# A change to a kernel

A Trainium2 kernel in raw Bass. Each change is traced through the code before it is run; then its result is given, and at the end why.

## The inputs

From the reference program:

~~~python
D_MODEL = 1024
BATCH = 1
SEQ = 512
DEPTH = 1
DEC_BATCH = 8
DEC_SEQ = 8
PAST_LEN = 4096
PAGE_SIZE = 128
N_META = 16
MLA_HEADS = 8
MLA_NOPE = 64
MLA_ROPE = 32
MLA_V = 64
MLA_KV_LORA = 256
MLA_Q_LORA = 768
MLA_SCALE = (MLA_NOPE + MLA_ROPE) ** -0.5
DSA_HEADS = 8
DSA_HEAD_DIM = 64
DSA_SCALE = DSA_HEAD_DIM ** -0.5
IDX_HEADS = 8
IDX_DIM = 64
TOPK_MAX = 256
D_FF = 2816
CONV_W = 3
ROPE_THETA = 10000.0
EPS = 1e-6
Q_BLOCK = 128
NEG_INF = -1e30
MIX_SIZES = (MLA_Q_LORA, MLA_KV_LORA, MLA_ROPE,
             DSA_HEADS * DSA_HEAD_DIM, DSA_HEADS * DSA_HEAD_DIM, DSA_HEADS * DSA_HEAD_DIM,
             IDX_HEADS * IDX_DIM, IDX_DIM, IDX_HEADS, D_MODEL, D_MODEL)
D_IN = (MLA_Q_LORA + MLA_KV_LORA + MLA_ROPE + 3 * DSA_HEADS * DSA_HEAD_DIM
        + IDX_HEADS * IDX_DIM + IDX_DIM + IDX_HEADS + 2 * D_MODEL)
kernel_name = 'mla_dsa_gated_hybrid_step'
~~~

The reference program's inputs, by name, type and shape:

~~~text
x_prompt: float32 [1, 512, 1024]
x_sample: float32 [8, 8, 1024]
cache_mla_ckv: float32 [1, 320, 128, 256]
cache_mla_kpe: float32 [1, 320, 128, 32]
cache_dsa_k: float32 [1, 320, 128, 8, 64]
cache_dsa_v: float32 [1, 320, 128, 8, 64]
cache_idx_k: float32 [1, 320, 128, 64]
state_ffn_conv: float32 [1, 8, 2, 2816]
page_table: int32 [8, 32]
meta_tokens: float32 [16, 1024]
norm1_g: float32 [1, 1024]
w_in: float32 [1, 1024, 5224]
g_q: float32 [1, 768]
g_kv: float32 [1, 256]
w_uq: float32 [1, 768, 8, 96]
w_uk: float32 [1, 256, 8, 64]
w_uv: float32 [1, 256, 8, 64]
w_br_a: float32 [1, 512, 1024]
w_br_b: float32 [1, 512, 1024]
w_o: float32 [1, 1024, 1024]
norm2_g: float32 [1, 1024]
w_ffn_g: float32 [1, 1024, 2816]
w_ffn_u: float32 [1, 1024, 2816]
ffn_conv_w: float32 [1, 3, 2816]
ffn_conv_b: float32 [1, 2816]
w_ffn_d: float32 [1, 2816, 1024]
final_g: float32 [1024]
~~~

## The kernel

This version passes the check below. Parts that the changes do not touch are left out, as marked.

~~~python
from contextlib import ExitStack
import numpy as np
import concourse.bass as bass
import concourse.mybir as mybir
F32 = mybir.dt.float32
I32 = mybir.dt.int32
U32 = mybir.dt.uint32
ACT = mybir.ActivationFunctionType
ALU = mybir.AluOpType
AX = mybir.AxisListType
D = 1024
KD = D // 128
NP = 528
# ... lines 14 to 16 left out
NS = NB * NT
H = 8
# ... lines 19 to 25 left out
NEG = -1e30
TAKEN = -3e38
DUMMY = 3e38
MLA_SCALE = 96.0 ** -0.5
DSA_SCALE = 64.0 ** -0.5
TOPK_P = 132
TOPK_S = 256
NTILE = 5
TW = [128, 128, 128, 128, 80]
NCOL = 592
LAST = 576
# ... lines 37 to 56 left out
class Signals:
# ... lines 58 to 60 left out
        self.last = Last()
    def sem(self, signal):
        name = SHARED.get(signal, signal)
        if name not in self.sems:
            self.sems[name] = self.ctx.enter_context(self.nc.semaphore(name))
        return self.sems[name]
    def tick(self, signal, *key, by=1):
        name = SHARED.get(signal, signal)
        self.count[name] = self.count.get(name, 0) + by
        assert (signal, *key) not in self.now or not key, (signal, key)
        self.now[(signal, *key)] = self.count[name]
        self.last.sem, self.last.value = self.sem(signal), self.count[name]
        return by
    def upto(self, signal, *key):
        return 1 if self.values is None else self.values[(signal, *key)]
# ... lines 76 to 82 left out
        self.mem, self.at, self.end = mem, start, end
    def take(self, *shape, dtype=F32):
        n = int(np.prod(shape))
        assert self.at + n <= self.end, ("SBUF", shape, self.at + n - self.end)
        v = self.mem[:, self.at:self.at + n]
        self.at += n
        if dtype is not F32:
            v = v.bitcast(dtype)
        if len(shape) == 2:
            v = v.rearrange("p (a b) -> p a b", a=shape[0])
        elif len(shape) == 3:
            v = v.rearrange("p (a b c) -> p a b c", a=shape[0], b=shape[1])
        elif len(shape) == 4:
            v = v.rearrange("p (a b c d) -> p a b c d", a=shape[0], b=shape[1], c=shape[2])
        return v
def token_cols(m):
    return slice(128 * m, 128 * m + TW[m])
def trunk(nc, I, O, scratch, events):
    ctx = ExitStack()
    with ctx:
        S = Signals(nc, ctx, events)
        sem, tick, upto, same, last = S.sem, S.tick, S.upto, S.same, S.last
        mem = ctx.enter_context(nc.sbuf_tensor("mem", [128, 53200], F32))
        PS = ctx.enter_context(nc.psum_tensor("PS", [128, 8, 512], F32))
        K = Region(mem, 0, 31000)
# ... lines 108 to 116 left out
        w_i = K.take(5, 8)
# ... lines 118 to 123 left out
        qT, kT, vm = K.take(H, NCOL), K.take(H, NP), K.take(5, 512)
        lent_end = K.at
        qiT, kiT = K.take(4, NCOL), K.take(NCOL)
        qb_at = K.at
        qbT, kbT, vb = K.take(4, NCOL), K.take(4, NCOL), K.take(5, 512)
# ... lines 129 to 156 left out
        ROW = HALF + NT
        pick_scores = mem[:, picks_at:picks_at + ROW]
# ... lines 159 to 171 stand in the diff
        top8_p = P.take(8)
        rows_at = P.at
        rows = P.take(5, 1024)
        q_wide = P.take(2, 512)
        prod_at = P.at
        prod = P.take(1024)
        v_sums = prod[:, 512:1024]
        dots_k = P.take(16, 64)
        sel_at = P.at
        p_sel = P.take(2, 64, 8)
        p_new = P.take(8, 64)
        s_sel = P.take(H, TOPK_S + NS)
        page, phys, hit = picked_up, picked_at, picked_at_up
        row_no = mem[:, picks_at + ROW:picks_at + ROW + 128].bitcast(U32).rearrange("p (a b) -> p a b", a=2)
        wide_tri = mem[:, tables_at:tables_at + 640]
        head_max, head_sum = P.take(8), P.take(8)
# ... lines 188 to 191 left out
        slots = [C2.take(2048) for _ in range(4)]
        slots[3:3] = [mem[:, vb_at:vb_at + 2048]]
        slots += [C.take(2048) for _ in range(3)]
# ... lines 195 to 197 left out
        row_scores = [C.take(ROW) for _ in range(2)]
# ... lines 199 to 255 left out
        banks, before = {}, {}
# ... lines 257 to 303 left out
        def load_x(sp, m):
            dst = x_all[:, m, :]
            if m == 0:
                sp.dma_start(dst[0:NM], I["meta_tokens"]).then_inc(sem(f"x_in{m}"), tick(f"x_in{m}", by=16))
# ... lines 308 to 324 left out
        def load_w(sp, name):
            w = I["w_in"][0].rearrange("(k p) n -> p k n", p=128)
            dst = w_view(name)
# ... lines 328 to 350 left out
        def act_unit(act, u):
# ... lines 352 to 355 left out
            act.wait_ge(sem("product"), upto("product", *u))
# ... lines 357 to 360 left out
            elif kind == "cq":
# ... lines 362 to 364 left out
                act.activation(junk[r, 768:1024], PS[r, b[1], 256:512], ACT.Square,
                                      accum_out=small[r, 32 + 2 * m:33 + 2 * m]).then_inc(
# ... lines 367 to 391 left out
        def act_turn(act, key):
# ... lines 393 to 395 left out
            cols = token_cols(m)
# ... lines 397 to 399 left out
            if kind in ("qi", "qb", "kb") and j == 0:
                dst = {"qi": qiT, "qb": qbT, "kb": kbT}[kind]
# ... lines 402 to 444 left out
            dve.wait_ge(sem("product"), upto("product", *u))
# ... lines 446 to 517 left out
        def pe_unit(pe, u):
# ... lines 519 to 527 left out
            cols = token_cols(m) if kind not in ("kn", "kl", "ql", "wt", "gt") else None
# ... lines 529 to 569 left out
            elif kind == "vm":
                pe.wait_ge(sem("wuv_in"), upto("wuv_in", 0))
                cols = token_cols(m) if m < 4 else slice(LAST, LAST + 16)
# ... lines 573 to 582 left out
            ins.then_inc(sem("product"), tick("product", *u))
# ... lines 584 to 611 left out
            eng.wait_ge(sem("product"), upto("product", "gt", len(gate_tiles) - 1))
# ... lines 613 to 620 left out
        def pe_sturn(pe, key, srcs, width, right=None):
# ... lines 622 to 624 left out
            bank = PS[:, sturn_bank(key), :].rearrange("p (a n) -> p a n", n=width)
# ... lines 626 to 657 left out
        def pe_index(pe):
# ... lines 659 to 673 left out
            def weigh(n):
                b, g = n
                no = index_steps.index(n)
                pe.wait_ge(sem("relued"), upto("relued", n))
                if no == 1:
                    pe.wait_ge(sem("index_new_out"), upto("index_new_out"))
                for part in range(2):
                    src = relu_i[:, 2 * (no % 2) + part, :].rearrange("p (q k) -> p q k", q=4)
                    for u in range(2):
                        for rt, r in enumerate((LO, HI)):
                            out = PS[64 * u:64 * u + 64, 4 + 2 * rt + g, 256 * part:256 * part + 256]
                            ins = pe.matmul(out.rearrange("p (q k) -> p q k", q=4), wb[r, 64 * b:64 * b + 64],
                                            src[r, :, 64 * u:64 * u + 64], start=b == 0 and part == 0,
                                            stop=b == NB - 1, skip_group_check=True)
                ins.then_inc(sem("weighed"), tick("weighed", n))
# ... lines 689 to 791 left out
            sp.dma_start(scratch["qT"], flat(qT)[0:96]).then_inc(sem("heads_stored"), tick("heads_stored", by=16))
            sp.wait_ge(sem("unit_act"), upto("unit_act", "kl", 0))
            sp.dma_start(scratch["kT"], flat(kT)[0:96]).then_inc(sem("heads_stored"), tick("heads_stored", by=16))
# ... lines 795 to 828 left out
        def pe_latent(pe):
            phase_a_done(pe)
            def turn(b, k):
                n = 4 * b + k
                pe.wait_ge(sem(f"ckv_in{n % 8}"), upto(f"ckv_in{n % 8}", n))
                slot = raw_slot(n).rearrange("p (j c) -> p j c", j=8)
                for u in range(2):
                    for f in range(2):
                        pe_sturn(pe, ("c", b, k, u, f),
                                 [slot[:, 4 * u + q, 128 * f:128 * f + 128] for q in range(4)], 128)
# ... lines 839 to 912 left out
            def close(b):
                pe.wait_ge(sem("fold_ready"), upto("fold_ready"))
                pe.wait_ge(sem("o_rows_out"), upto("o_rows_out", b))
                pe_sturn(pe, ("o", b), [o_rows[:, 128 * f:128 * f + 128] for f in range(2)], 64, right=fold)
# ... lines 917 to 928 left out
        def act_latent(act):
            phase_a_done(act)
            def exp(b):
                row = row_scores[b % 2]
                act.wait_ge(sem("neg_max"), upto("neg_max", b))
                act.activation(row, row, ACT.Exp, bias=col[:, b % 2, 0:1], accum_out=col[:, b % 2, 1:2]).then_inc(
                    sem("exped"), tick("exped", b))
# ... lines 936 to 940 left out
            def dots(b):
# ... lines 942 to 966 left out
                if b == NB - 1:
                    act.dma_start(vb[:, 0:4, :], O["new_v_p"][0, 0, 0:512].rearrange("(m p) h d -> p m (h d)", p=128)
                                  ).then_inc(sem("vb_back"), tick("vb_back", by=16))
                    act.dma_start(flat(qT)[0:96], scratch["qT"]).then_inc(sem("heads_back"), tick("heads_back", by=16))
# ... lines 971 to 974 left out
            def outputs(b):
# ... lines 976 to 981 left out
                st = col[:, b % 2, :]
                act.activation(st[:, 5:7], st[:, 0:4:2], ACT.Exp, bias=st[:, 4:5], scale=-1.0).then_inc(
                    sem("halves_exped"), tick("halves_exped", b))
            def close(b):
                act.wait_ge(sem("o_lat_done"), upto("o_lat_done", b))
                act.wait_ge(sem("sum_inverse"), upto("sum_inverse", b))
                act.activation(o_rows, PS[:, 2, 0:KVL], ACT.Copy, scale=col[:, b % 2, 10:11]).then_inc(
                    sem("o_rows_out"), tick("o_rows_out", b))
                act_sturn(act, ("o", b), o_lat[:, :, 64 * b:64 * b + 64],
                          PS[:, sturn_bank(("o", b)), 0:128].rearrange("p (a n) -> p a n", a=2))
# ... lines 992 to 997 left out
            act.copy(oT_s, PS[:, 0, 0:256].rearrange("p (a n) -> p a n", a=4)).then_inc(
# ... lines 999 to 1004 left out
        def pick(dve, link, step):
            r, k = divmod(step, 3)
            top = picked_at[:, 8 * r:8 * r + 8]
            if k == 0:
                link(dve.max(top, pick_scores))
            elif k == 1:
                dve.max_index(picked[:, 8 * r:8 * r + 8], top, pick_scores)
            else:
                link(dve.match_replace(pick_scores, top, pick_scores, TAKEN))
                same(("picks_done",), ("chain_dve",))
        FINDS = NPG + 3 + NT
        def find_rows(dve, link, i):
# ... lines 1017 to 1038 left out
            elif i == NPG + 1:
                dve.scalar_tensor_tensor(out=phys[q], in0=phys[q], scalar=float(PAGE), in1=off_f[q],
                                                op0=ALU.mult, op1=ALU.add).then_inc(
# ... lines 1042 to 1053 left out
        def dve_latent(dve, link):
            phase_a_done(dve)
            dve.memset(flat3(qpe_z), 0.0).then_inc(sem("zeroed"), tick("zeroed"))
            dve.tensor_tensor(fold, ident[:, 0:64], ident[:, 64:128], ALU.add).then_inc(
                sem("fold_ready"), tick("fold_ready"))
            def top(b):
                st = col[:, b % 2, :]
                dve.wait_ge(sem("swapped"), upto("swapped", b))
                link(dve.tensor_copy(st[:, 2:4], PS[:, 3, 0:2]))
                dve.tensor_tensor(st[:, 4:5], st[:, 0:1], st[:, 2:3], ALU.min).then_inc(
                    sem("top_ready"), tick("top_ready", b))
            def divide(b):
                st = col[:, b % 2, :]
# ... lines 1067 to 1071 left out
                dve.tensor_tensor(st[:, 10:11], st[:, 9:10], st[:, 5:6], ALU.mult).then_inc(
                    sem("sum_inverse"), tick("sum_inverse", b))
            scored_so_far = 0
            for b in range(NB):
# ... lines 1076 to 1089 left out
                dve.memset(row[NS:128, HALF:ROW], NEG)
                dve.scalar_tensor_tensor(out=row[0:64, HALF:ROW], in0=PS[0:64, 0, 0:NT],
                                                scalar=MLA_SCALE, in1=causal8[0:64], op0=ALU.mult, op1=ALU.add).then_inc(
                    sem("new_scored"), tick("new_scored", b))
                dve.wait_ge(last.sem, last.value)
# ... lines 1095 to 1097 left out
                    sem("neg_max"), tick("neg_max", b))
            top(NB - 1)
# ... lines 1100 to 1139 stand in the diff
            eng.wait_ge(sem("o_s_done"), upto("o_s_done", 0))
            eng.wait_ge(sem("o_s_out"), upto("o_s_out", 0))
# ... lines 1142 to 1166 stand in the diff
                    pe.wait_ge(sem("pturn_out"), upto("pturn_out", pturns[n - 3]))
                bank = PS[:, 4 + n % 2, :]
                at = 0
                for src in srcs:
                    k, w = src.shape
                    ins = pe.transpose(bank[0:w, at:at + k], src, ident[0:k, 0:k])
                    at += k
                ins.then_inc(sem("pturned"), tick("pturned", t))
            def tiles_of(m):
                return [(128 * k, 128) for k in range(min(m + 1, 4))] + ([(512, 16)] if m == 4 else [])
# ... lines 1177 to 1191 stand in the diff
                if kind == "b" and m == 4:
# ... lines 1193 to 1206 stand in the diff
                    pe.wait_ge(sem("o_b_out"), upto("o_b_out", g - 1))
                for p in range(4):
                    ins = pe.transpose(PS[:, 3, 128 * p:128 * p + 128], v_sums[:, 128 * p:128 * p + 128], ident)
                ins.then_inc(sem("v_turned"), tick("v_turned", g))
            def weigh_rows(x):
                q = x[0]
                g, i = q // 4, q % 4
                if q == 0:
                    for last_one in [x for x in groups_p if x[1] == 4][-2:]:
                        group_read(pe, last_one)
# ... lines 1217 to 1224 left out
                ins.then_inc(sem("v_used"), tick("v_used", q))
                if i == 0 and g:
# ... lines 1227 to 1233 stand in the diff
            act.wait_ge(sem("heads_stored"), upto("heads_stored"))
            act.dma_start(flat(kT)[0:96], scratch["kT"]).then_inc(sem("heads_back"), tick("heads_back", by=16))
            act.dma_start(mem[:, lent_end:qb_at], scratch["qi"]).then_inc(sem("qi_back"), tick("qi_back", by=16))
# ... lines 1237 to 1305 stand in the diff
                w, n = QW[g[1]], step_no[g]
# ... lines 1307 to 1312 stand in the diff
                dve.wait_ge(sem("v_turned"), upto("v_turned", g))
                dve.wait_ge(sem("o_new_out"), upto("o_new_out"))
                c = slice(4 * g, 4 * g + 4)
                for par in range(2):
                    r = slice(64 * par, 64 * par + 64)
                    ins = dve.tensor_tensor(oT_b[r, :, 512 + 4 * g:516 + 4 * g],
                                            PS[r, 3, :].rearrange("p (q n) -> p n q", q=4)[:, par:par + 103:34, :],
                                            prod[r, 0:512].rearrange("p (a b q) -> p b a q", a=4, b=2)[:, par, :, c],
                                            ALU.add)
# ... lines 1322 to 1354 stand in the diff
                else:
# ... lines 1356 to 1387 stand in the diff
        def score_rows(dve, q):
            dve.wait_ge(sem(f"rows_in{q % 5}"), upto(f"rows_in{q % 5}", "k", q))
            dve.wait_ge(sem(f"q_wide_in{q % 2}"), upto(f"q_wide_in{q % 2}", q))
            dve.wait_ge(last.sem, last.value)
# ... lines 1392 to 1394 left out
            dve.wait_ge(last.sem, last.value)
            dve.tensor_reduce(dots_k[:, :, q], rows[:, q % 5, :].rearrange("p (a d) -> p a d", d=64), AX.X, ALU.add).then_inc(
                sem("k_scored"), tick("k_scored", q))
        def sp_prompt(sp):
            phase_c_done(sp)
            wait_stored(sp, "vb")
            sp.dma_start(vb_last[0:16], O["new_v_p"][0, 0, 512:528].rearrange("l h d -> l (h d)")).then_inc(
                sem("vb_last_in"), tick("vb_last_in", by=16))
            sp.dma_start(wi_last[0:16], w_i[NS:NS + 16, 4, :]).then_inc(
                sem("wi_last_in"), tick("wi_last_in", by=16))
# ... lines 1405 to 1418 left out
        def pe_sparse(pe):
            for h in range(H):
                par = slice(64 * (h % 2), 64 * (h % 2) + 64)
# ... lines 1422 to 1447 left out
        def act_sparse(act):
            act.wait_ge(sem("sel_shifted"), upto("sel_shifted"))
            act.activation(s_sel[0:NS], s_sel[0:NS], ACT.Exp).then_inc(sem("sel_exped"), tick("sel_exped"))
# ... lines 1451 to 1456 left out
            act.copy(p_new[0:NS], PS[0:NS, 2, :].rearrange("p (h q) -> p h q", h=H)).then_inc(
# ... lines 1458 to 1460 left out
            act.copy(prod[:, 0:512], PS[:, 7, :]).then_inc(sem("o_new_out"), tick("o_new_out"))
        def dve_sparse(dve, link):
            q = slice(0, NS)
            dve.wait_ge(sem("new_dots"), upto("new_dots"))
            bias = new_bias[q].rearrange("p a b -> p (a b)").unsqueeze(1).to_broadcast([NS, 4, NS])
# ... lines 1466 to 1486 left out
        mix_no = {x: i for i, x in enumerate(mix_units)}
# ... lines 1488 to 1492 left out
        piece_no = {x: i for i, x in enumerate(pieces)}
        def piece_slot(x):
            return w_slots[:, piece_no[x] % 6, :]
        def x_rows(m):
            if m == 0:
                return [(slice(0, NM), None), (slice(NM, 128), slice(0, 128 - NM))]
            if m < 4:
                return [(slice(0, 128), slice(128 * m - NM, 128 * m + 128 - NM))]
            return [(slice(NS, NS + 16), slice(512 - NM, 512))]
# ... lines 1502 to 1509 left out
                sem(f"gates_in{i % 4}"), tick(f"gates_in{i % 4}", u, by=16))
        def sp_merge(sp):
# ... lines 1512 to 1524 stand in the diff
                    sem("w_out_in"), tick("w_out_in", by=16))
            for m in range(NTILE):
                for part, src in x_rows(m):
                    rows_in = I["meta_tokens"] if src is None else I["x_prompt"][0, src, :]
# ... lines 1529 to 1541 left out
            for i, x in enumerate(pieces):
# ... lines 1543 to 1546 left out
                if x[0] == "up":
                    kind, p = x[1]
                    src = I["w_ffn_" + kind][0].rearrange("(k p) n -> p k n", p=128)[:, :, 256 * p:256 * p + 256]
                    dst = piece_slot(x).rearrange("p (k n) -> p k n", k=KD)
                else:
# ... lines 1552 to 1555 left out
                    dst = piece_slot(x)[:, 0:512 * k].rearrange("p (k n) -> p k n", k=k)
                sp.dma_start(dst, src).then_inc(sem(f"piece_in{i % 6}"), tick(f"piece_in{i % 6}", x, by=16))
# ... lines 1558 to 1562 left out
            sp.dma_start(O["new_conv_s"][0].rearrange("b j f -> (b j) f"), conv_out[0:16]).then_inc(
                sem("final_store"), tick("final_store", by=16))
            sp.dma_start(O["new_conv_p"][0, 0], conv_out[16:18]).then_inc(
                sem("final_store"), tick("final_store", by=16))
            for m in range(NTILE):
                sp.wait_ge(sem("y_ready"), upto("y_ready", m))
                for part, dst in x_rows(m):
                    if dst is not None:
                        sp.dma_start(O["y_prompt"][0, dst, :], x2[part, m, :]).then_inc(
                            sem("final_store"), tick("final_store", by=16))
                if m == 4:
                    sp.dma_start(O["y_sample"].rearrange("b t d -> (b t) d"), x2[0:NS, m, :]).then_inc(
                        sem("final_store"), tick("final_store", by=16))
            sp.wait_ge(sem("final_store"), upto("final_store"))
# ... lines 1577 to 1586 stand in the diff
                if i >= 3:
                    pe.wait_ge(sem("mixed"), upto("mixed", *mix_units[i - 3]))
                w = branch_w[ft // 4][j][:, :, 128 * (ft % 4):128 * (ft % 4) + 128]
                for bank, c in zip(mix_banks(i), (slice(0, UP_A), slice(UP_A, NCOL))):
                    for k in range(4):
# ... lines 1592 to 1599 stand in the diff
                pe.wait_ge(sem("x_normed"), upto("x_normed", m))
# ... lines 1601 to 1687 left out
        def act_merge(act):
            for m in range(NTILE):
# ... lines 1690 to 1692 left out
                act.activation(x_norm[0:TW[m], m % 2, :], x2[0:TW[m], m, :], ACT.Square,
                                      accum_out=small[0:TW[m], m:m + 1]).then_inc(
# ... lines 1695 to 1697 left out
            act.copy(conv_w, PS[:, 6, 0:88]).then_inc(sem("conv_w_out"), tick("conv_w_out"))
            for f in range(NF + 1):
                if f < NF:
# ... lines 1701 to 1710 left out
                    act.copy(cs[:, :, 0:2], PS[:, 6, 0:16].rearrange("p (b j) -> p b j", b=NB)).then_inc(
# ... lines 1712 to 1717 left out
                    act.copy(cp[:, 514:530], PS[:, b + 2, 576 - UP_A:UP_B]).then_inc(
                        sem("conv_in_ready"), tick("conv_in_ready", f))
                    act.wait_ge(last.sem, last.value)
# ... lines 1721 to 1723 left out
                    act.copy(last_two[:, s2, 16:18], cp[:, 528:530]).then_inc(sem("last_two_ready"), tick("last_two_ready", f))
# ... lines 1725 to 1729 left out
                if f:
                    act.wait_ge(sem("conv_turned"), upto("conv_turned", f - 1))
                    act.copy(conv_out[0:18, 128 * (f - 1):128 * f], PS[0:18, 7, 0:128]).then_inc(
                        sem("conv_turned_out"), tick("conv_turned_out", f - 1))
            for m in range(NTILE):
                act.wait_ge(sem("y_summed"), upto("y_summed", 1, m))
                act.activation(flat(conv_sig)[0:TW[m], 0:D], x2[0:TW[m], m, :], ACT.Square,
                                      accum_out=small[0:TW[m], m:m + 1]).then_inc(
# ... lines 1738 to 1748 left out
        def mix(dve, link, ft, j):
# ... lines 1750 to 1754 left out
            to = g if j else o
# ... lines 1756 to 1843 left out
        def _(sp):
# ... lines 1845 to 1870 left out
                sp.wait_ge(sem("product"), upto("product", last, 4))
# ... lines 1872 to 1877 left out
        def _(gp):
# ... lines 1879 to 1919 left out
        def _(act):
# ... lines 1921 to 1941 left out
        def _(dve):
# ... lines 1943 to 1987 left out
        def _(pe):
            pe.wait_ge(sem("ident_in"), upto("ident_in"))
            def turn(key, srcs, name="turned"):
                if turn_before[key]:
                    p = turn_before[key]
                    pe.wait_ge(sem("h_ready"), upto("h_ready", p)) if p[0] == "h" else pe.wait_ge(sem("turned_act"), upto("turned_act", *p))
                bank = PS[:, turn_bank[key], :].rearrange("p (a n) -> p a n", a=4)
                for i, s in enumerate(srcs):
                    n, w = s.shape
                    ins = pe.transpose(bank[0:w, i, 0:n], s, ident[0:n, 0:n])
                ins.then_inc(sem(name), tick(name, *(key if name == "turned" else (key,))))
# ... lines 1999 to 2041 left out
    def link(ins):
        ins.then_inc(S.sem("chain_dve"), S.tick("chain_dve"))
        eng.wait_ge(S.last.sem, S.last.value)
# ... lines 2045 to 2053 left out
_OUTS = {
# ... lines 2055 to 2085 left out
def build(nc, arrays, events):
    I = {n: nc.dram_tensor("in_" + n, a.shape, mybir.dt.from_np(a.dtype), kind="ExternalInput").ap()
         for n, a in arrays.items()}
    O = {n: nc.dram_tensor("out_" + n, s, F32, kind="ExternalOutput").ap() for n, s in _OUTS.items()}
# ... lines 2090 to 2101 left out
~~~

## The check

Each version is built for the chip and then run in the instruction-level simulator with its race detector on. The run must end, and the outputs must be finite and agree with the reference within bounds. A version can fail by a data race, a semaphore race, a deadlock, NaN or inf, wrong values, a read of memory that it has not written, or a refusal by the build. The simulator fills memory that was never written with NaN and refuses most reads of bytes that still belong to an earlier tile. The race detector takes semaphore waits and drains, with what follows from them, as order. Queue order serves between TensorE's matmuls and transposes, except in the row-tile case below; on another engine it does not order a compute instruction's write after an earlier compute instruction's read, whatever the distance. It also counts as data races, when nothing orders them, two engines on one PSUM bank and 32-partition quadrant, reads included; two matmuls from different row tiles of one tiling mode into one bank and quadrant; and two Pool instructions in which different Q7 cores both read or both write the same 16 partitions, the cores being counted from each operand's start partition. A wait on an engine's compute instruction covers its earlier compute instructions. Most reads of SBUF or PSUM bytes last written under another tensor's name are refused, padding included.

## Change 1, to the kernel above

~~~diff
--- before.py
+++ after.py
@@ -159,13 +159,12 @@
         assert picks_at + ROW <= 53200 - TOPK_S - 64
         P = Region(mem, K.at, 53200 - TOPK_S - 64)
         oT_a, oT_b = P.take(4, NCOL), P.take(4, NCOL)
-        P.take(640)
+        P.take(368)
         score_acc = P.take(4 + NP)
         mask_s = P.take(NP)
-        probs = P.take(3, NP)
-        probs_T = P.take(2, 640)
+        probs = P.take(4, NP)
+        probs_T = P.take(4, 512)
         relu_p = P.take(2, NP)
-        o_tok = P.take(2, 512)
         vb_last = P.take(512)
         wi_last = P.take(8)
         stat = P.take(6, 4)
@@ -1100,40 +1099,41 @@
             divide(NB - 1)
         KEYS = [128, 256, 384, 512, NP]
         QW = [128, 128, 128, 128, 16]
-        groups_p = []
         TILES_P = [4, 0, 1, 2, 3]
-        before_p = {m: TILES_P[i - 1] if i else None for i, m in enumerate(TILES_P)}
-        for m in TILES_P:
-            groups_p += [("i", m, h) for h in range(H)] if m else []
-            groups_p += [(kind, m, h) for kind in ("ab" if m else "ba") for h in range(H)]
-        group_no = {g: i for i, g in enumerate(groups_p)}
-        steps_p = [g for g in groups_p if g[0] != "i"]
+        pairs_p = [(kind, m, i) for m in TILES_P for kind in ("ab" if m else "ba") for i in range(H // 2)]
+        pair_no = {x: n for n, x in enumerate(pairs_p)}
+        heads_of = lambda x: [(x[0], x[1], 2 * x[2]), (x[0], x[1], 2 * x[2] + 1)]
+        pair_of = lambda g: (g[0], g[1], g[2] // 2)
+        steps_p = [g for x in pairs_p for g in heads_of(x)]
         step_no = {g: i for i, g in enumerate(steps_p)}
-        v_cost = [{4: 0, 0: 3, 1: 5, 2: 6, 3: 8}[g[1]] for g in steps_p]
-        v_upto = [NS * sum(v_cost[:n + 1]) // sum(v_cost) for n in range(len(steps_p))]
-        v_step = {q: next(n for n in range(len(steps_p)) if v_upto[n] > q) for q in range(NS)}
-        pe_order = []
-        for n, g in enumerate(steps_p + [None] * 4):
-            if g:
-                if g[0] == "a" and g[2] == 0 and g[1]:
-                    pe_order += [("score", ("i", g[1], h)) for h in range(H)]
-                pe_order.append(("score", g))
+        v_cost = [{4: 0, 0: 3, 1: 5, 2: 6, 3: 8}[x[1]] for x in pairs_p]
+        v_upto = [NS * sum(v_cost[:n + 1]) // sum(v_cost) for n in range(len(pairs_p))]
+        v_step = {q: next(n for n in range(len(pairs_p)) if v_upto[n] > q) for q in range(NS)}
+        index_pair = {8 * t + 4 + i: ("i", TILES_P[t + 1], i) for t in range(4) if TILES_P[t + 1] for i in range(4)}
+        pe_order = [("score", ("i", TILES_P[0], i)) for i in range(4)]
+        for n, x in enumerate(pairs_p + [None] * 2):
+            if x:
+                pe_order.append(("score", x))
                 pe_order += [("v", (q,)) for q in range(NS) if v_step[q] == n]
-            if 2 <= n < len(steps_p) + 2:
-                pe_order.append(("turn", steps_p[n - 2]))
-            if 3 <= n < len(steps_p) + 3:
-                pe_order.append(("weigh", steps_p[n - 3]))
-            if n >= 4 and steps_p[n - 4][2] == H - 1:
-                pe_order.append(("close", steps_p[n - 4]))
-        pturns = [({"turn": "P", "close": "O"}[kind], g) for kind, g in pe_order if kind in ("turn", "close")]
+            if n >= 2:
+                pe_order.append(("weigh", pairs_p[n - 2]))
+            if n in index_pair:
+                pe_order.append(("score", index_pair[n]))
+            if 1 <= n < len(pairs_p) + 1:
+                pe_order += [("turn", g) for g in heads_of(pairs_p[n - 1])]
+        groups_p = [g for what, x in pe_order if what == "score" for g in heads_of(x)]
+        banks_p, bank_before = {}, {}
+        for n, g in enumerate(groups_p):
+            banks_p[g] = [2 * (n % 2), 2 * (n % 2) + 1] if g[1] == 4 else [(0, 2, 7)[n % 3]]
+            bank_before[g] = [e for e in (next((e for e in groups_p[n - 1::-1] if b in banks_p[e]), None)
+                                          for b in banks_p[g]) if e] if n else []
+        pturns = [("P", g) for what, g in pe_order if what == "turn"]
         pturn_no = {t: i + 1 for i, t in enumerate(pturns)}
         def q_cols(m):
             return slice(128 * m, 128 * m + 128) if m < 4 else slice(LAST, LAST + 16)
         def scores_at(g):
-            n = 2 * (group_no[g] % 2)
-            if g[1] < 4:
-                return PS[:, n, :]
-            return PS[:, n:n + 2, :].rearrange("p a b -> p (a b)")
+            b = banks_p[g]
+            return PS[:, b[0], :] if len(b) == 1 else PS[:, b[0]:b[0] + 2, :].rearrange("p a b -> p (a b)")
         def group_read(eng, g):
             eng.wait_ge(sem("relu_p_done" if g[0] == "i" else "masked"), upto("relu_p_done" if g[0] == "i" else "masked", g))
         def phase_c_done(eng):
@@ -1142,25 +1142,32 @@
             eng.wait_ge(sem("picks_done"), upto("picks_done"))
         def pe_prompt(pe):
             phase_c_done(pe)
-            def score(g):
-                kind, m, h = g
-                n = group_no[g]
-                if n >= 2:
-                    group_read(pe, groups_p[n - 2])
-                out = scores_at(g)[0:QW[m]]
-                par = slice(64 * (h % 2), 64 * (h % 2) + 64)
+            def score(x):
+                kind, m, i = x
+                cols = [(slice(0, min(KEYS[m], 512)),) * 2]
+                if m == 4:
+                    last_col = 512 if kind == "a" else LAST
+                    cols.append((slice(512, NP), slice(last_col, last_col + 16)))
                 if kind == "i":
                     pe.wait_ge(sem("qi_back"), upto("qi_back"))
-                    q, keys, last_col = qiT[par, h // 2, q_cols(m)], kiT[par], LAST
-                elif kind == "b":
-                    q, keys, last_col = qbT[par, h // 2, q_cols(m)], kbT[par, h // 2], LAST
-                else:
+                elif kind == "a":
                     pe.wait_ge(sem("heads_back"), upto("heads_back"))
-                    q, keys, last_col = qT[0:96, h, q_cols(m)], kT[0:96, h], 512
-                ins = pe.matmul(out[:, 0:min(KEYS[m], 512)], q, keys[:, 0:min(KEYS[m], 512)], start=True, stop=True)
-                if m == 4:
-                    ins = pe.matmul(out[:, 512:NP], q, keys[:, last_col:last_col + 16], start=True, stop=True)
-                ins.then_inc(sem("scored_p"), tick("scored_p", g))
+                for g in heads_of(x):
+                    for e in bank_before[g]:
+                        group_read(pe, e)
+                for to, key_cols in cols:
+                    for g in heads_of(x):
+                        h = g[2]
+                        par = slice(64 * (h % 2), 64 * (h % 2) + 64)
+                        if kind == "i":
+                            q, keys = qiT[par, h // 2, q_cols(m)], kiT[par]
+                        elif kind == "b":
+                            q, keys = qbT[par, h // 2, q_cols(m)], kbT[par, h // 2]
+                        else:
+                            q, keys = qT[0:96, h, q_cols(m)], kT[0:96, h]
+                        ins = pe.matmul(scores_at(g)[0:QW[m], to], q, keys[:, key_cols], start=True, stop=True)
+                        if to.stop == KEYS[m]:
+                            ins.then_inc(sem("scored_p"), tick("scored_p", g))
             def turn(t, srcs):
                 n = pturn_no[t]
                 if n >= 3:
@@ -1177,15 +1184,15 @@
             def turn_probs(g):
                 kind, m, h = g
                 w, n = QW[m], step_no[g]
-                pe.wait_ge(sem("exped_p"), upto("exped_p", g))
-                turn(("P", g), [probs[0:w, n % 3, a:a + k] for a, k in tiles_of(m)])
-            def weigh(g):
-                kind, m, h = g
-                w, n = QW[m], step_no[g]
+                pe.wait_ge(sem("normed_" + kind), upto("normed_" + kind, g))
+                turn(("P", g), [probs[0:w, n % 4, a:a + k] for a, k in tiles_of(m)])
+            def weigh(x):
+                kind, m, i = x
+                w, n = QW[m], pair_no[x]
                 tiles = tiles_of(m)
-                pe.wait_ge(sem("pturn_out"), upto("pturn_out", ("P", g)))
-                if n >= 2:
-                    pe.wait_ge(sem("o_out"), upto("o_out", steps_p[n - 2]))
+                pe.wait_ge(sem("pturn_out"), upto("pturn_out", ("P", heads_of(x)[1])))
+                if n >= 4:
+                    pe.wait_ge(sem("o_out"), upto("o_out", pairs_p[n - 4]))
                 v = vm if kind == "a" else vb
                 if kind == "b":
                     pe.wait_ge(sem("vb_back"), upto("vb_back"))
@@ -1193,14 +1200,13 @@
                     pe.wait_ge(sem("vb_last_in"), upto("vb_last_in"))
                 for k, (a, rows_k) in enumerate(tiles):
                     vk = v[0:rows_k, k, :] if kind == "a" or k < 4 else vb_last[0:16]
-                    ins = pe.matmul(PS[0:w, 6 + n % 2, 0:64], probs_T[0:rows_k, n % 2, k * w:k * w + w],
-                                    vk[:, 64 * h:64 * h + 64], start=k == 0, stop=k == len(tiles) - 1)
-                ins.then_inc(sem("o_done"), tick("o_done", g))
-            def close(g):
-                pe.wait_ge(sem("o_out"), upto("o_out", g))
-                w = QW[g[1]]
-                o = o_tok[0:w, 0 if g[0] == "a" else 1, :]
-                turn(("O", g), [o[:, 128 * i:128 * i + 128] for i in range(4)])
+                    for j, g in enumerate(heads_of(x)):
+                        h = g[2]
+                        ins = pe.matmul(PS[64 * j:64 * j + 64, 6, 128 * (n % 4):128 * (n % 4) + w],
+                                        vk[:, 64 * h:64 * h + 64],
+                                        probs_T[0:rows_k, step_no[g] % 4, k * w:k * w + w],
+                                        start=k == 0, stop=k == len(tiles) - 1)
+                ins.then_inc(sem("o_done"), tick("o_done", x))
             def turn_v(g):
                 pe.wait_ge(sem("v_sums_out"), upto("v_sums_out", g))
                 if g:
@@ -1227,7 +1233,7 @@
                     turn_v(g - 1)
             pe_sparse(pe)
             for kind, g in pe_order:
-                {"score": score, "turn": turn_probs, "weigh": weigh, "close": close, "v": weigh_rows}[kind](g)
+                {"score": score, "turn": turn_probs, "weigh": weigh, "v": weigh_rows}[kind](g)
             turn_v(NS // 4 - 1)
         def act_prompt(act):
             act.wait_ge(sem("o_lat_done"), upto("o_lat_done", NB - 1))
@@ -1237,69 +1243,74 @@
             phase_c_done(act)
             act.copy(oT_a[:, :, 512:512 + NS], oT_s)
             act_sparse(act)
+            def relu(g):
+                kind, m, h = g
+                w = QW[m]
+                act.wait_ge(sem("scored_p"), upto("scored_p", g))
+                last_i = {1: 4, 2: 1, 3: 2}.get(m)
+                if h >= 2 or last_i:
+                    act.wait_ge(sem("acc_done"), upto("acc_done", ("i", m, h - 2) if h >= 2 else ("i", last_i, 6 + h)))
+                act.activation(relu_p[0:w, h % 2, 0:KEYS[m]], scores_at(g)[0:w, 0:KEYS[m]], ACT.Relu,
+                                      scale=0.125).then_inc(
+                    sem("relu_p_done"), tick("relu_p_done", g))
+            def exp(g):
+                kind, m, h = g
+                w, n = QW[m], step_no[g]
+                act.wait_ge(sem("masked"), upto("masked", g))
+                st = stat[0:w, n % 6, :]
+                act.activation(probs[0:w, n % 4, 0:KEYS[m]], probs[0:w, n % 4, 0:KEYS[m]], ACT.Exp,
+                                      bias=st[:, 0:1], scale=-1.0, accum_out=st[:, 2:3]).then_inc(
+                    sem("exped_p"), tick("exped_p", g))
+            def norm(g):
+                kind, m, h = g
+                w, n = QW[m], step_no[g]
+                act.wait_ge(sem("inverted_p"), upto("inverted_p", g))
+                act.activation(probs[0:w, n % 4, 0:KEYS[m]], probs[0:w, n % 4, 0:KEYS[m]], ACT.Copy,
+                                      scale=stat[0:w, n % 6, 3:4]).then_inc(
+                    sem("normed_a"), tick("normed_a", g))
             def out(g):
                 kind, m, h = g
                 w, n = QW[m], step_no[g]
                 t = ("P", g)
                 act.wait_ge(sem("pturned"), upto("pturned", t))
-                if n >= 2:
-                    act.wait_ge(sem("o_done"), upto("o_done", steps_p[n - 2]))
+                if n >= 4:
+                    act.wait_ge(sem("o_done"), upto("o_done", pair_of(steps_p[n - 4])))
                 bank = PS[:, 4 + pturn_no[t] % 2, :]
                 full = min(m + 1, 4) * w
-                ins = act.copy(probs_T[:, n % 2, 0:full], bank[:, 0:full])
+                ins = act.copy(probs_T[:, n % 4, 0:full], bank[:, 0:full])
                 if m == 4:
-                    ins = act.copy(probs_T[0:16, n % 2, full:full + w], bank[0:16, full:full + w])
+                    ins = act.copy(probs_T[0:16, n % 4, full:full + w], bank[0:16, full:full + w])
                 ins.then_inc(sem("pturn_out"), tick("pturn_out", t))
-            def outputs_out(g):
-                kind, m, h = g
-                w, t = QW[m], ("O", g)
-                act.wait_ge(sem("pturned"), upto("pturned", t))
-                dst = oT_a if kind == "a" else oT_b
-                act.copy(dst[:, :, q_cols(m)], PS[:, 4 + pturn_no[t] % 2, 0:4 * w]
-                                .rearrange("p (a n) -> p a n", a=4)).then_inc(
-                    sem("pturn_out"), tick("pturn_out", t))
-            for what, g in pe_order:
-                if what == "v":
-                    q = g[0]
-                    if q % 4 == 3:
+            def output_out(x):
+                kind, m, i = x
+                w, n = QW[m], pair_no[x]
+                act.wait_ge(sem("o_done"), upto("o_done", x))
+                act.copy((oT_a if kind == "a" else oT_b)[:, i, q_cols(m)],
+                                PS[:, 6, 128 * (n % 4):128 * (n % 4) + w]).then_inc(
+                    sem("o_out"), tick("o_out", x))
+            for n in range(4):
+                for g in heads_of(("i", TILES_P[0], n)):
+                    relu(g)
+            for n, x in enumerate(pairs_p + [None] * 2):
+                if x:
+                    for g in heads_of(x):
+                        exp(g)
+                    for q in [q for q in range(3, NS, 4) if v_step[q] == n]:
                         act.wait_ge(sem("v_used"), upto("v_used", q))
                         if q > 4:
                             act.wait_ge(sem("v_turned"), upto("v_turned", q // 4 - 1))
                         act.copy(v_sums, PS[:, 1, :]).then_inc(sem("v_sums_out"), tick("v_sums_out", q // 4))
-                    continue
-                kind, m, h = g
-                w = QW[m]
-                if what == "turn":
-                    out(g)
-                    continue
-                if what == "close":
-                    outputs_out(g)
-                    continue
-                if what == "weigh":
-                    n = step_no[g]
-                    act.wait_ge(sem("inverted_p"), upto("inverted_p", g))
-                    act.wait_ge(sem("o_done"), upto("o_done", g))
-                    if h == 0 and before_p[m] is not None:
-                        act.wait_ge(sem("pturned"), upto("pturned", ("O", (kind, before_p[m], H - 1))))
-                    act.activation(o_tok[0:w, 0 if kind == "a" else 1, 64 * h:64 * h + 64],
-                                          PS[0:w, 6 + n % 2, 0:64], ACT.Copy, scale=stat[0:w, n % 6, 3:4]).then_inc(
-                        sem("o_out"), tick("o_out", g))
-                    continue
-                if kind == "i":
-                    act.wait_ge(sem("scored_p"), upto("scored_p", g))
-                    last_i = {1: 4, 2: 1, 3: 2}.get(m)
-                    if h >= 2 or last_i:
-                        act.wait_ge(sem("acc_done"), upto("acc_done", ("i", m, h - 2) if h >= 2 else ("i", last_i, 6 + h)))
-                    act.activation(relu_p[0:w, h % 2, 0:KEYS[m]], scores_at(g)[0:w, 0:KEYS[m]], ACT.Relu,
-                                          scale=0.125).then_inc(
-                        sem("relu_p_done"), tick("relu_p_done", g))
-                    continue
-                n = step_no[g]
-                act.wait_ge(sem("masked"), upto("masked", g))
-                st = stat[0:w, n % 6, :]
-                act.activation(probs[0:w, n % 3, 0:KEYS[m]], probs[0:w, n % 3, 0:KEYS[m]], ACT.Exp,
-                                      bias=st[:, 0:1], scale=-1.0, accum_out=st[:, 2:3]).then_inc(
-                    sem("exped_p"), tick("exped_p", g))
+                if n >= 2:
+                    output_out(pairs_p[n - 2])
+                if n in index_pair:
+                    for g in heads_of(index_pair[n]):
+                        relu(g)
+                if 1 <= n < len(pairs_p) + 1:
+                    for g in heads_of(pairs_p[n - 1]):
+                        out(g)
+                if x and x[0] == "a":
+                    for g in heads_of(x):
+                        norm(g)
         def dve_prompt(dve, link):
             phase_c_done(dve)
             def invert(g):
@@ -1307,6 +1318,11 @@
                 st = stat[0:w, n % 6, :]
                 dve.wait_ge(sem("exped_p"), upto("exped_p", g))
                 dve.reciprocal(st[:, 3:4], st[:, 2:3]).then_inc(sem("inverted_p"), tick("inverted_p", g))
+                if g[0] == "b":
+                    dve.wait_ge(sem("inverted_p"), upto("inverted_p", g))
+                    p = probs[0:w, n % 4, 0:KEYS[g[1]]]
+                    dve.tensor_scalar(p, p, st[:, 3:4], None, ALU.mult).then_inc(
+                        sem("normed_b"), tick("normed_b", g))
             dve_sparse(dve, link)
             added = 0
             def add_rows(g):
@@ -1322,33 +1338,31 @@
                 ins.then_inc(sem("o_b_out"), tick("o_b_out", g))
             dve.wait_ge(sem("mask_in"), upto("mask_in"))
             dve.memset(score_acc[:, 0:4], DUMMY)
-            for g in groups_p:
+            def sum_index(g):
                 kind, m, h = g
                 w, keys = QW[m], KEYS[m]
-                if kind == "i":
-                    if m == 4:
-                        dve.wait_ge(sem("wi_last_in"), upto("wi_last_in"))
-                    weight = w_i[0:w, m, h:h + 1] if m < 4 else wi_last[0:16, h:h + 1]
-                    acc = score_acc[0:w, 4:4 + keys]
-                    dve.wait_ge(sem("relu_p_done"), upto("relu_p_done", g))
+                if m == 4:
+                    dve.wait_ge(sem("wi_last_in"), upto("wi_last_in"))
+                weight = w_i[0:w, m, h:h + 1] if m < 4 else wi_last[0:16, h:h + 1]
+                acc = score_acc[0:w, 4:4 + keys]
+                dve.wait_ge(sem("relu_p_done"), upto("relu_p_done", g))
+                dve.wait_ge(last.sem, last.value)
+                r = relu_p[0:w, h % 2, 0:keys]
+                if h == 0:
+                    ins = dve.tensor_scalar(acc, r, weight, None, ALU.mult)
+                else:
+                    ins = dve.scalar_tensor_tensor(out=acc, in0=r, scalar=weight, in1=acc, op0=ALU.mult,
+                                                   op1=ALU.add)
+                ins.then_inc(sem("acc_done"), tick("acc_done", g))
+                if h == H - 1:
                     dve.wait_ge(last.sem, last.value)
-                    r = relu_p[0:w, h % 2, 0:keys]
-                    if h == 0:
-                        ins = dve.tensor_scalar(acc, r, weight, None, ALU.mult)
-                    else:
-                        ins = dve.scalar_tensor_tensor(out=acc, in0=r, scalar=weight, in1=acc, op0=ALU.mult,
-                                                       op1=ALU.add)
-                    ins.then_inc(sem("acc_done"), tick("acc_done", g))
-                    if h == H - 1:
-                        dve.wait_ge(last.sem, last.value)
-                        d = min(128 * m, 512)
-                        link(dve.memset(score_acc[0:w, 0:4], DUMMY))
-                        link(dve.tensor_tensor(acc[:, d:keys], acc[:, d:keys], wide_tri[0:w, 512:512 + keys - d],
-                                               ALU.add))
-                    continue
-                n = step_no[g]
-                p = probs[0:w, n % 3, 0:keys]
-                st = stat[0:w, n % 6, :]
+                    d = min(128 * m, 512)
+                    link(dve.memset(score_acc[0:w, 0:4], DUMMY))
+                    link(dve.tensor_tensor(acc[:, d:keys], acc[:, d:keys], wide_tri[0:w, 512:512 + keys - d],
+                                           ALU.add))
+            def mask_scores(g):
+                kind, m, h = g
+                w, keys, n = QW[m], KEYS[m], step_no[g]
                 if kind == "a" or m == 0:
                     d = 512 - min(128 * m, 512)
                     mask = wide_tri[0:w, d:d + keys]
@@ -1356,32 +1370,44 @@
                     mask = mask_s[0:w, 0:keys]
                 scale = -MLA_SCALE if kind == "a" else -DSA_SCALE
                 dve.wait_ge(sem("scored_p"), upto("scored_p", g))
-                if n >= 6:
-                    dve.wait_ge(sem("o_out"), upto("o_out", steps_p[n - 6]))
-                if n >= 3:
-                    dve.wait_ge(sem("pturned"), upto("pturned", ("P", steps_p[n - 3])))
-                dve.tensor_tensor_reduce(p, scores_at(g)[0:w, 0:keys], mask, scale, -NEG, ALU.add, ALU.min,
-                                                st[:, 0:1]).then_inc(
+                if n >= 4:
+                    dve.wait_ge(sem("pturned"), upto("pturned", ("P", steps_p[n - 4])))
+                dve.tensor_tensor_reduce(probs[0:w, n % 4, 0:keys], scores_at(g)[0:w, 0:keys], mask, scale, -NEG,
+                                                ALU.add, ALU.min, stat[0:w, n % 6, 0:1]).then_inc(
                     sem("masked"), tick("masked", g))
-                if kind == "a" and m:
-                    rounds = TOPK_P // 8 + 1
-                    all_s = score_acc[0:w, 0:4 + keys]
-                    for _ in range(rounds * h // H, rounds * (h + 1) // H):
-                        link(dve.max(top8_p[0:w], all_s))
-                        link(dve.match_replace(all_s, top8_p[0:w], all_s, TAKEN))
-                    if h == H - 1:
-                        link(dve.tensor_scalar(mask_s[0:w, 0:keys], score_acc[0:w, 4:4 + keys], -2e38, NEG,
-                                               ALU.is_gt, ALU.mult))
-                        d = min(128 * m, 512)
-                        link(dve.tensor_tensor(mask_s[0:w, d:keys], mask_s[0:w, d:keys],
-                                               wide_tri[0:w, 512:512 + keys - d], ALU.add))
-                if n >= 2:
-                    invert(steps_p[n - 2])
+            def pick(g):
+                kind, m, h = g
+                w, keys = QW[m], KEYS[m]
+                rounds = TOPK_P // 8 + 1
+                all_s = score_acc[0:w, 0:4 + keys]
+                for _ in range(rounds * h // H, rounds * (h + 1) // H):
+                    link(dve.max(top8_p[0:w], all_s))
+                    link(dve.match_replace(all_s, top8_p[0:w], all_s, TAKEN))
+                if h == H - 1:
+                    link(dve.tensor_scalar(mask_s[0:w, 0:keys], score_acc[0:w, 4:4 + keys], -2e38, NEG,
+                                           ALU.is_gt, ALU.mult))
+                    d = min(128 * m, 512)
+                    link(dve.tensor_tensor(mask_s[0:w, d:keys], mask_s[0:w, d:keys],
+                                           wide_tri[0:w, 512:512 + keys - d], ALU.add))
+            for n in range(4):
+                for g in heads_of(("i", TILES_P[0], n)):
+                    sum_index(g)
+            for n, x in enumerate(pairs_p):
+                picking = x[0] == "a" and x[1]
+                for g in heads_of(x):
+                    mask_scores(g)
+                if picking:
+                    pick(heads_of(x)[0])
+                if n in index_pair:
+                    for g in heads_of(index_pair[n]):
+                        sum_index(g)
+                for g in heads_of(x):
+                    invert(g)
+                if picking:
+                    pick(heads_of(x)[1])
                 while 4 * added + 4 < NS and v_step[4 * added + 4] < n:
                     add_rows(added)
                     added += 1
-            for g in steps_p[-2:]:
-                invert(g)
             for g in range(added, NS // 4):
                 add_rows(g)
             same(("o_b_ready",), ("o_b_out", NS // 4 - 1))
@@ -1512,13 +1538,13 @@
             br = [I[x][0].rearrange("(k p) n -> p k n", p=128) for x in ("w_br_a", "w_br_b")]
             for u in mix_units[0:4]:
                 load_back(sp, u)
-            sp.wait_ge(sem("o_done"), upto("o_done", ("a", 3, H - 1)))
+            sp.wait_ge(sem("o_done"), upto("o_done", ("a", 3, H // 2 - 1)))
             for n in range(2):
                 for i in range(2):
                     sp.dma_start(branch_w[n][i], br[i][:, :, 512 * n:512 * n + 512]).then_inc(
                         sem(f"branch_w_in{n}"), tick(f"branch_w_in{n}", by=16))
             sp.wait_ge(sem("o_b_ready"), upto("o_b_ready"))
-            sp.wait_ge(sem("o_out"), upto("o_out", steps_p[-1]))
+            sp.wait_ge(sem("o_out"), upto("o_out", pairs_p[-1]))
             for n in range(2):
                 sp.dma_start(w_out[:, n], I["w_o"][0].rearrange("(k p) n -> p k n", p=128)
                                     [:, :, 512 * n:512 * n + 512]).then_inc(
@@ -1577,10 +1603,11 @@
         def mix_banks(i):
             return 2 * (i % 3), 2 * (i % 3) + 1
         def pe_merge(pe):
-            for g in groups_p[-2:]:
+            for g in groups_p[-3:]:
                 group_read(pe, g)
             for t in pturns[-2:]:
                 pe.wait_ge(sem("pturn_out"), upto("pturn_out", t))
+            pe.wait_ge(sem("o_out"), upto("o_out", pairs_p[-1]))
             pe.wait_ge(sem("o_b_ready"), upto("o_b_ready"))
             for i, (ft, j) in enumerate(mix_units):
                 pe.wait_ge(sem(f"branch_w_in{ft // 4}"), upto(f"branch_w_in{ft // 4}"))
@@ -1592,8 +1619,6 @@
                         ins = pe.matmul(PS[:, bank, 0:c.stop - c.start], w[:, k, :], (oT_a, oT_b)[j][:, k, c],
                                         start=k == 0, stop=k == 3)
                 ins.then_inc(sem("branch_dots"), tick("branch_dots", ft, j))
-            for g in steps_p[-2:]:
-                pe.wait_ge(sem("o_out"), upto("o_out", g))
             pe.wait_ge(sem("mixed"), upto("mixed", *mix_units[-1]))
             pe.wait_ge(sem("w_out_in"), upto("w_out_in"))
             def h2_turn(m):
~~~

### Trace

1. The hunks in order.
 - Allocation: `P.take(640)` becomes 368, `probs` 3 to 4 slots, `probs_T` 2x640 to 4x512, `o_tok` goes.
 - Schedule: pairs of heads; `banks_p`, `bank_before`, `index_pair`.
 - PE: `score` per pair in banks 0/1, 2/3 or 0, 2, 7; `turn_probs` waits `normed_a`/`normed_b`; `weigh` writes transposed output to bank 6; `close` goes.
 - ACT: `relu`, `exp`, `norm`, `out`, `output_out`.
 - DVE: `invert` also scales kind "b"; `sum_index`, `mask_scores`, `pick`.
 - Merge: new keys for `o_done` and `o_out`, three `group_read`s, the `o_out` wait moved to the front.

2. Space. The change is -272 (gap) + 528 (`probs`) + 768 (`probs_T`) - 1024 (`o_tok`) = 0, so `vb_last` and everything later stay put. `score_acc` starts 272 floats earlier, inside the old gap. Does anything live there? `wide_tri` sits at `tables_at`, which is set in left-out lines; no printed line puts it in the gap. This stays a small residual doubt.

3. Pair numbering: m=4 is 0-7, m=0 8-15, m=1 16-23, m=2 24-31, m=3 32-39. `index_pair` gives n=12-15 for m=1, 20-23 for m=2, 28-31 for m=3. Picking for m=1 runs at n=16-19 and writes `mask_s` at n=19; sums for m=2 begin at n=20. So `score_acc` is free, and `mask_s` is read at 20-23 and rewritten at 27 behind linked waits. No stale mask.

4. Scores. For kinds "i" and "b" the heads of a pair lie at partitions 0-63 and 64-127, which are different row tiles. Do they share a bank? m=4 uses [0,1] and [2,3]; m<4 uses (0,2,7)[n%3], and adjacent groups differ. Reuse waits `group_read` of the last user: group 24 (bank 0) waits group 22, group 25 (bank 2) waits 23, group 27 waits 24. Each wait follows that group's `scored_p`, so matmul order is covered too. The tick fires when `to.stop == KEYS[m]`: 128..512 once for m<4, 528 on the second matmul for m=4.

5. Bank 7 is first used by group 26 with an empty `bank_before`. ACT reads it in `act_sparse` for `prod`. PE has by then waited `relu_p_done`, which ACT issues after `act_sparse`, so that read is covered. Bank 6 is first written after `pturn_out`, also later on ACT.

6. Bank 6 holds four pairs in column groups of 128. `weigh` waits only `o_out` of n-4 explicitly. Can PE write pair n+1 while ACT reads pair n? ACT iteration n+2 runs `output_out(pairs_p[n])`, then `out` for pair n+1. `weigh(n+1)` waits `pturn_out` of pair n+1's second head, which covers the earlier read. No collision. In the other direction `output_out(n)` waits `o_done(n)`; the next `weigh` waits as just shown.

7. Accumulation in bank 6: j=0 writes partitions 0-63 and j=1 writes 64-127, different quadrants. The Trainium skill's PSUM page says `first_mm` clears bits, not data, over bank times written quadrants, so interleaving the heads is safe and older columns keep their data. All operands start at row 0. The product V.T @ probs_T gives [64, w], with h%2 picking the half and i=h//2 the slice, the same layout as the old transposed `o_tok`.

8. Probability slots. `mask_scores` of step n waits `pturned` of n-4, whose turn waited `normed_*`; thus exp, scaling and PE read are finished. Stat slot n%6: step n-6 was normalised before its turn, earlier than turn n-4. `probs_T` slot n%4: `out` waits `o_done` of step n-4's pair. For m=4, 4*16+16=80 columns; for m=3, 512. Both fit 512.

9. Scaling. For "b", `reciprocal` raises `inverted_p`, DVE waits on it, then scales in place. For "a", ACT waits `inverted_p`, which follows `exped_p`. Both orders hold before `turn_probs`, and normalising before the product is the same algebra.

10. Main cycle, middle trip n=20. PE: score 20, v rows, weigh 18, index, turn 19. ACT: exp 20, v copy, output 18, relu, out 19. DVE: mask 20, sums, invert 20. Mask 20 needs turn 18 (PE iteration 19). Weigh 18 needs out 18 (ACT iteration 19). Relu follows output 18, whose weigh precedes the index score. Invert 20 needs exp 20. At n=13 (kind "a"), norm follows relu on ACT and invert follows the sums on DVE. Nothing points forward. On the first trips, relu of h>=2 waits `acc_done` h-2 in matching order; at the end, turns stop at n=40 and weighs at n=41, on both PE and ACT.

11. Could `turn_v` deadlock? PE at row 4g+4 waits `o_b_out(g-1)`, issued at the end of DVE iteration v_step[4g]+1. With 64 rows and cost 176, v_step for q=0,4,...,60 is 8,12,16,18,20,22,24,26,28,30,32,33,34,36,37,38. A gap of 0 would hang, and a gap of 1 in an index iteration would hang, since the sums need an index score behind the v rows. Gaps in 20-23 and 28-31 are 2. Gaps of 1 occur only at 33, 34, 37, 38, without index work; there DVE needs only score n, exp n and earlier turns. No hang. For the last group, `turn_v(15)` waits `o_b_out(14)`, which DVE issues at the end of its last iteration, n=39.

12. v rows use bank 1 and turned sums bank 3; q=0 waits the last two m=4 groups, ("b",4,6) and ("b",4,7), covering [0,1] and [2,3]. Later scores avoid banks 1 and 3. The row-weighing lines are left out in part, and are unchanged.

13. Same-engine DVE: `sum_index` waits `last` before each write; every `pick` instruction is linked. The inner name `pick` shadows the outer one only inside `dve_prompt`, which makes no call to the outer one in the printed lines.

14. Merge. `branch_w` waits `o_done` of ("a",3,3), after all "a" scores, weighs and the index scores. PE waits the last three groups (0, 2, 7), two turns (4, 5), the last `o_out` (6) and `o_b_ready` (3). All eight banks are clear, bank 1 by the last `turn_v`.

15. Weighing. The riskiest new access is ACT's bank 6 read against the next `weigh`; the `pturn_out` wait after `output_out` closes it. The `turn_v` cycle closes by the row spacing. What remains is the shortened gap, with its placement in left-out lines. The forecast is a pass.

Verdict before the run: it passes the check (chance of passing: 83 in 100).

### Result

The version passed the check. It also gave the right result on a Trainium2 chip.

## Why change 1 passed

A near version failed with a data race:

~~~text
RaceCondition: Single-core race (core 0)
READ(mem) without proper synchronization with prior op WRITE(mem) which is Activation instruction #799, but this READ is only synchronized with Activation instructions through #798.
Prior Instruction I-3389 : ACT TensorCopy wait:S[o_done]>=40 out=[dt.float32@mem_set+32167:[[53200, 128], [1, 128]]] in=[dt.float32@PS_set+3456:[[4096, 128], [1, 128]]]  update:S[o_out]++1
[cut]
~~~

From that version to this one:

~~~diff
--- before.py
+++ after.py
@@ -1608,4 +1608,5 @@
             for t in pturns[-2:]:
                 pe.wait_ge(sem("pturn_out"), upto("pturn_out", t))
+            pe.wait_ge(sem("o_out"), upto("o_out", pairs_p[-1]))
             pe.wait_ge(sem("o_b_ready"), upto("o_b_ready"))
             for i, (ft, j) in enumerate(mix_units):
@@ -1619,5 +1620,4 @@
                                         start=k == 0, stop=k == 3)
                 ins.then_inc(sem("branch_dots"), tick("branch_dots", ft, j))
-            pe.wait_ge(sem("o_out"), upto("o_out", pairs_p[-1]))
             pe.wait_ge(sem("mixed"), upto("mixed", *mix_units[-1]))
             pe.wait_ge(sem("w_out_in"), upto("w_out_in"))
~~~

The easiest place to break is the merge's first read of `oT_b`. Before the change, the copy into `oT_a` or `oT_b` was `outputs_out`, and it raised `pturn_out` under an ("O", g) key. The loop over `pturns[-2:]` in `pe_merge` therefore covered the last output copy. In the new version `pturns` holds only ("P", g), and the copy is `output_out`, which raises `o_out`.

ACT runs `out` for the last pair at n=40 and `output_out(pairs_p[-1])` at n=41. So the last `pturn_out` covers everything on ACT except that final copy. `o_b_ready` comes from DVE, and the printed lines give it no later ACT instruction.

What holds is `pe.wait_ge(sem("o_out"), upto("o_out", pairs_p[-1]))`, placed before the `mix_units` loop.

The near version had that wait after the loop. Its message names an ACT TensorCopy that waits for `o_done>=40`. It reads `PS_set+3456`, which is bank 6 column 384, the slot of pair 39 (39 % 4 = 3). The unsynchronised READ of `mem` is likely the PE matmul on `oT_b[:, k, c]` with k=3; the message does not name it. "through #798" against #799 fits `out` followed by `output_out`. The rule that a cross-engine read must be ordered after its writer, by waits and drains with what follows from them, comes from the message and the check.

The trace in hindsight. Step 14 decided it, but only in part. It lists "the last `o_out` (6)" as one of the waits that clear PSUM banks. The same wait also orders PE's read of `oT_b` in SBUF after ACT's last copy, and the near version broke there. Step 1 noticed the wait "moved to the front" and no step asked why.

Step 15 is false in "The riskiest new access is ACT's bank 6 read": the near run puts the risk at the SBUF read in the merge. The row steps recounted in step 11, the zero sum in step 2 and the bank reuse in step 4 are right.

Step 2's doubt about the gap cut from 640 to 368 rested on left-out lines; the pass settles it for the check, and the correct chip result agrees. Step 12 rested partly on left-out row-weighing lines.

To carry over. When a change moves a producer's last copy to another semaphore, check that each consumer has, before its first read, a wait that names the new signal or one that covers it (such as the signal of a later compute instruction of that engine), for the SBUF bytes as well as the PSUM bank.
